# A change to a kernel

A Trainium2 kernel in Tile. Each change is traced through the code before it is run; then its result is given, and at the end why.

## The inputs

From the reference program:

~~~python
D_MODEL = 1024
BATCH = 1
SEQ = 512
DEPTH = 2
WIDTH_A = D_MODEL // 2
HEAD_DIM_A = 64
N_HEADS_A = WIDTH_A // HEAD_DIM_A
DILATED_BRANCHES = ((128, 1), (512, 4), (2048, 16))
ROPE_THETA = 10000.0
WIDTH_R = D_MODEL // 4
N_HEADS_R = 4
V_DIM_R = WIDTH_R // N_HEADS_R
QK_DIM_R = V_DIM_R // 2
RET_CHUNK = 128
WIDTH_G = D_MODEL // 4
N_HEADS_G = 4
V_DIM_G = WIDTH_G // N_HEADS_G
QK_DIM_G = V_DIM_G // 2
GLA_LOW_RANK = 16
GLA_TAU = 16.0
GLA_CHUNK = 64
MIX_WIDTH = WIDTH_A + WIDTH_R + WIDTH_G
PROJ_SIZES = (WIDTH_A, WIDTH_A, WIDTH_A,
              N_HEADS_R * QK_DIM_R, N_HEADS_R * QK_DIM_R, WIDTH_R, WIDTH_R,
              N_HEADS_G * QK_DIM_G, N_HEADS_G * QK_DIM_G, WIDTH_G, WIDTH_G, GLA_LOW_RANK)
PROJ_WIDTH = sum(PROJ_SIZES)
D_FF = 128 * ((8 * D_MODEL // 3 + 127) // 128)
CONV_WIDTH = 3
DEEPNORM_ALPHA = (2 * DEPTH) ** 0.25
DEEPNORM_BETA = (8 * DEPTH) ** -0.25
LN_EPS = 1e-5
HEAD_NORM_EPS = 1e-6
A_WIDTH = 512
A_CONV = 3
B_WIDTH = 512
def setup_inputs(seed=0):
    out = dict(first_inputs(seed))
    for name, value in second_inputs(seed + 1).items():
        if name != "x":
            out[name + "_2"] = value
    return out
def setup_inputs(seed=0):
    import zlib
    import numpy as np
    out = dict(_drawn_inputs(seed))
    spreads = {}
    factors = {'b_alpha': 5.006,
     'mix_scale': 3.635,
     'conv_b': 4.278,
     'ab_conv_b_bias_2': 5.798,
     'ab_ln_g_2': 2.968,
     'ab_ln_b_2': 7.905,
     'diff_lam_2': 2.88,
     'diff_norm_g_2': 3.28,
     'moe_br_g_2': 37.185,
     'moe_br_e_2': 21.751}
    for name, (base, spread) in spreads.items():
        noise = np.random.default_rng([zlib.crc32(name.encode()), seed]).standard_normal(out[name].shape)
        drawn = base * np.exp(spread * noise) if base else spread * noise
        out[name] = jnp.asarray(drawn.astype(out[name].dtype))
    for name, factor in factors.items():
        out[name] = (out[name] * factor).astype(out[name].dtype)
    return out
~~~

## The kernel

This version passes the check below. Parts that the changes do not touch are left out, as marked.

~~~python
import math
from contextlib import ExitStack, nullcontext
from itertools import chain, islice
import numpy as np
import concourse.bacc as _bacc
import concourse.bass as bass
import concourse.tile as tile
from concourse import mybir
from concourse.bass_utils import run_bass_kernel_spmd
F32 = mybir.dt.float32
F32R = mybir.dt.float32r
I32 = mybir.dt.int32
I16 = mybir.dt.int16
U16 = mybir.dt.uint16
BF16 = mybir.dt.bfloat16
U32 = mybir.dt.uint32
AF = mybir.ActivationFunctionType
OP = mybir.AluOpType
AX = mybir.AxisListType
PSUM = bass.MemoryType.PSUM
DRAM = bass.MemoryType.DRAM
T = 512
D = 1024
NT = 4
KD = 8
DFF = 2816
# ... lines 27 to 38 stand in the diff
RND = 12582912.0
NPT = 24
NPP = 3
NP0 = 20
NPD = 5
NPB = 2
def constants():
    f = np.float32
    c = {}
    c["c_ident"] = np.eye(128, dtype=f)
    p = np.arange(128)
    j = np.arange(512)
    sw = np.zeros((128, 128), f)
    sw[p, (p // 32) * 32 + (p % 32 + 16) % 32] = 1.0
    c["c_swap"] = sw
    a, b = p[:, None], p[None, :]
    same = (a // 64) == (b // 64)
    c["c_bt"] = np.stack([((a <= b) & same) / 16.0, ((a > b) & same) / 16.0], 1).astype(f)
    c["c_blk"] = (same / 64.0).astype(f)
    c["c_gmask"] = ((a <= b) & same).astype(np.uint32)
    c["c_bdmask"] = ((p[:, None] // 32) == (np.arange(256)[None, :] // 64)).astype(f)
    d = p[:, None] - (j[None, :] - 384)
    cnt = (d >= 0) * ((d <= 128).astype(np.int64) + (d % 4 == 0) + (d % 16 == 0))
    with np.errstate(divide="ignore"):
        c["c_lnc"] = np.where(cnt > 0, 8.0 * np.log(np.maximum(cnt, 1).astype(np.float64)), NEG).astype(f)
    lg = np.log(1.0 - 2.0 ** (-5.0 - np.arange(4.0)))
    e = j[None, :] - p[:, None]
    dec = np.where(e[None] >= 0, np.exp(lg[:, None, None] * np.maximum(e, 0)[None]), 0.0) * 32 ** -0.5
    c["c_decay"] = np.ascontiguousarray(dec.transpose(1, 0, 2)).astype(f)
    c["c_tri"] = np.stack([(a < b), np.ones_like(a < b)], 1).astype(f)
    c["c_iota"] = np.tile(np.arange(128, dtype=f)[None], (128, 1))
    q = np.arange(64)
    e = q % 32
    pre, left = e < PRE, q >= 32
    key = np.where(pre, -100.0 + 10 * e, e / 64)
    col = np.zeros((128, 24), f)
    col[:64, 0] = -1000.0 * left
    col[:64, 1] = key
    col[:64, 2] = np.where(pre, 0.0, 2.0)
    col[:64, 3] = e
    for jj in range(2):
# ... lines 80 to 86 stand in the diff
    row[:32, 64:96] = 64.0 * np.eye(32)
    row[:, 96:] = 64.0 * np.arange(NB)
    c["c_row"] = row
    c["c_isscale"] = ((np.arange(48) // 8) % 3 == 1).astype(f).reshape(48, 1)
    c["c_desc"] = np.tile(np.concatenate([4.0 - np.arange(4), (32.0 - np.arange(32)) / 64]).astype(f)[None], (128, 1))
    n = np.arange(0, 2048)
    lr = np.log(np.maximum(n, 1).astype(f) / f(16)) / f(math.log(8.0))
    bk = np.where(n < 16, n, np.minimum(16 + (lr * f(16)).astype(np.int32), 31))
    thr = np.array([0] + [int(np.argmax(bk >= b)) for b in range(1, 32)])
    c["c_thr"] = thr[p % 32].astype(f).reshape(128, 1)
    u = np.arange(640)
    dist = 511 - u
    bk = np.where(dist < 16, dist, 15 + (dist[:, None] >= thr[None, 16:]).sum(1))
    c["c_wind"] = np.concatenate([(bk[None] == np.arange(32)[:, None]) & (dist >= 0), np.where(dist >= 0, 0.0, NEG)[None]]).astype(f)
    c["c_cneg"] = np.where(a >= b, 0.0, NEG).astype(f)
    c["c_step"] = np.arange(T, dtype=f)[None]
    c["c_eq4"] = ((p[:, None] // 32) == np.arange(4)[None, :]).astype(f)
    inv = (1.0 / (f(10000.0) ** (np.arange(0, 64, 2, dtype=f) / f(64)))).astype(f)
    ang = (np.arange(T, dtype=f)[:, None] * inv[None, :]).astype(f)
    cr, sr = np.cos(ang).T, np.sin(ang).T
    c["c_ropea"] = np.stack([np.tile(cr, (4, 1)), np.tile(np.concatenate([-sr, sr]), (2, 1))], 1).astype(f)
    inv = (1.0 / (f(10000.0) ** (np.arange(0, 32, 2, dtype=f) / f(32)))).astype(f)
    ang = (np.arange(T, dtype=f)[:, None] * inv[None, :]).astype(f)
    cr = np.concatenate([np.cos(ang).T, np.cos(ang).T])
    sr = np.concatenate([-np.sin(ang).T, np.sin(ang).T])
    c["c_roper"] = np.stack([np.tile(cr, (4, 1)), np.tile(sr, (4, 1))], 1).astype(f)
    return c
def run(gen):
# ... lines 115 to 127 left out
def bcast(ap_row, n):
    return bass.AP(tensor=ap_row.tensor, offset=ap_row.offset, ap=[[0, 128], [1, n]])
# ... lines 130 to 150 left out
class Halves:
# ... lines 152 to 155 left out
    def split(self, engs):
        self.w = [self.K.split(raw[:, :, s * 128:s * 128 + 128], [8, 128], engs[s]) for raw in self.raw for s in range(2)]
    def load(self):
        self.w = []
        for ap in self.cols:
            raw = self.K.load(ap, [8, 256])
            self.w += [self.K.split(raw[:, :, s * 128:s * 128 + 128], [8, 128]) for s in range(2)]
# ... lines 163 to 176 left out
class HybridStart:
# ... lines 178 to 182 left out
    def load(self):
        K = self.K
        self.w = []
        for hf in range(2):
# ... lines 187 to 190 left out
            for q in range(2):
                h, lo = K.split_buf([2, 400])
                K.hilo(h[:, :, :384], lo[:, :, :384], raw[:, q * 2:q * 2 + 2])
                K.hilo(h[:, :, 384:], lo[:, :, 384:], wag[:, q * 2:q * 2 + 2])
                self.w.append((h, lo))
    def tile(self, t):
# ... lines 197 to 200 left out
        for k in range(KD):
            h, lo = self.w[k // 2]
            K.mm3(acc[:, :400], K.xh[:, k, ts], K.xl[:, k, ts], h[:, k % 2], lo[:, k % 2], k == 0, k == KD - 1)
# ... lines 204 to 208 left out
class ModStart:
    lag = 0
    def __init__(self, K, l, hv):
        self.K, self.l, self.hv = K, l, hv
        self.load, self.first, self.fetch, self.split = hv.load, hv.first, hv.fetch, hv.split
    def begin(self, ab, eng=None):
        self.ab = ab
        for i, p in enumerate((1, 0)):
            (eng or self.K.nc.gpsimd).dma_start(ab[:, i], bcast(self.K.mod[self.l][p], D))
# ... lines 218 to 222 left out
class OutProj:
    def __init__(self, K, w, order, scale=None, after=None):
        self.K, self.order, self.scale, self.after = K, order, scale, after
        self.wo = w.rearrange("(k p) n -> p k n", p=128)
        self.ws, self.acc, self.raws, self.ready, self.begun, self.tag = {}, {}, {}, {}, True, None
    def fetch(self, i):
        self.raws[i] = self.K.load(self.wo[:, self.order[i]:self.order[i] + 2], [2, D])
# ... lines 230 to 239 left out
    def weights(self, i):
# ... lines 241 to 243 left out
        for s in range(2):
            self.ws[self.order[i] + s] = self.K.split(raw[:, s], [D])
# ... lines 246 to 261 left out
    def products(self, t, ks, hfs, start, stop):
# ... lines 263 to 267 left out
        for k in ks:
            h, lo = self.ws[k]
            for hf in hfs:
                cs = slice(hf * 512, hf * 512 + 512)
                K.mm3(self.acc[t, hf], K.xh[:, k, ts], K.xl[:, k, ts], h[:, cs], lo[:, cs], start and k == ks[0], stop and k == ks[-1])
# ... lines 273 to 295 left out
class Final:
# ... lines 297 to 299 left out
    def begin(self, ab, eng=None):
        self.g = ab[:, 0:1]
        (eng or self.K.nc.gpsimd).dma_start(self.g[:, 0], bcast(self.K.I["final_norm_g_2"], D))
# ... lines 303 to 305 left out
    def split(self, engs):
        pass
# ... lines 308 to 312 left out
class Kern:
    def __init__(self, ctx, tc, ins, outs, upto=None):
# ... lines 315 to 318 left out
        self.psum = ctx.enter_context(tc.tile_pool(name="psum", bufs=4, space=PSUM))
# ... lines 320 to 327 left out
        self.x = b.tile([128, NT, D], F32, name="x")
# ... lines 329 to 338 left out
        self.dram = ctx.enter_context(tc.tile_pool(name="dram", bufs=1, space=DRAM))
        self.mod = [self.dram.tile([6, D], F32, name="mod%d" % i) for i in range(2)]
# ... lines 341 to 378 left out
    def split(self, src, shape, eng=None):
        h, l = self.split_buf(shape)
        self.hilo(h, l, src, eng)
        return h, l
# ... lines 383 to 399 left out
    def fm_half(self, ps, w, hf):
        ts = slice(hf * 256, hf * 256 + 256)
        for k in range(KD):
            self.mm3(ps[:, ts], w[0][:, k], w[1][:, k], self.xh[:, k, ts], self.xl[:, k, ts], k == 0, k == KD - 1, skip_group_check=True)
# ... lines 404 to 448 left out
    def hybrid(self, l, start):
# ... lines 450 to 453 left out
        else:
            xd = self.dram.tile([T, D], F32, name="xspill%d" % l)
            xsrc = xd.rearrange("(t p) d -> p t d", p=128)
            sc.dma_start(xsrc, self.x)
        with ExitStack() as es:
            pa = es.enter_context(tc.tile_pool(name="attn", bufs=1, reuse_waits="tile"))
# ... lines 460 to 477 left out
            def centered(t, dst, src):
# ... lines 479 to 481 left out
                v.tensor_reduce(m, src, axis=AX.X, op=OP.add)
# ... lines 483 to 487 left out
            def tm_proj(c0, n, dst):
                kper = 2048 // n
                acc = [self.mm("acc") for _ in range(NT)]
                for k0 in range(0, KD, kper):
                    raw = self.load(w_in[:, k0:k0 + kper, c0:c0 + n], [kper, n])
                    for s in range(2):
                        kh = kper // 2
                        h, lo = self.split(raw[:, s * kh:(s + 1) * kh], [kh, n])
                        for t in range(NT):
                            ts = slice(t * 128, (t + 1) * 128)
                            for k in range(kh):
                                kk = k0 + s * kh + k
                                self.mm3(acc[t][:, :n], self.xh[:, kk, ts], self.xl[:, kk, ts], h[:, k], lo[:, k], kk == 0, kk == KD - 1)
# ... lines 501 to 508 left out
            def gla_decays():
# ... lines 510 to 515 left out
                for t in range(NT):
                    ts = slice(t * 128, (t + 1) * 128)
                    nc.tensor.matmul(ps[:, ts], agT[:, ts], wal, start=(t == 0), stop=True, skip_group_check=True)
# ... lines 519 to 526 left out
                for t in range(NT):
                    ts = slice(t * 128, (t + 1) * 128)
                    nc.tensor.matmul(ps[:, ts], la[:, ts], c["c_bt"][:, 0], start=(t == 0), stop=True, skip_group_check=True)
# ... lines 530 to 532 left out
                for t in range(NT):
                    ts = slice(t * 128, (t + 1) * 128)
                    nc.tensor.matmul(ps[:, ts], c["c_bt"][:, 1], la[:, ts], start=(t == 0), stop=True, skip_group_check=True)
# ... lines 536 to 541 left out
            def blocks(c0, n, emit):
                late = None
                for cc in range(0, n, 256):
                    raw = self.load(w_in[:, :, c0 + cc:c0 + cc + 256], [8, 256])
                    for s in range(2):
                        r = emit((cc // 128) + s, self.fm(self.split(raw[:, :, s * 128:(s + 1) * 128], [8, 128])))
# ... lines 548 to 602 left out
            def g_steps():
                sb = [self.mm() for _ in range(4)]
                for t in range(NT):
                    ts = slice(t * 128, (t + 1) * 128)
                    for h in range(4):
                        hs = slice(32 * h, 32 * h + 32)
                        nc.tensor.matmul(sb[h][:, ts], kt[hs, ts], qt[hs, ts], start=(t == 0), stop=True, skip_group_check=True,
# ... lines 610 to 623 left out
                for j in range(2):
                    ps = self.mm("acc")
                    for t in range(NT):
                        ts = slice(t * 128, (t + 1) * 128)
                        for hh in range(2):
                            h = 2 * j + hh
                            nc.tensor.matmul(ps[64 * hh:64 * hh + 64, ts], kv[:, t, 128 + 64 * h:192 + 64 * h], att[:, h, ts],
                                             start=(t == 0), stop=False, skip_group_check=True)
                    for n in range(1, 8):
                        ns = slice(64 * n, 64 * n + 64)
                        nc.tensor.matmul(ps[:, ns], kvm[:, n - 1, 128 * j:128 * j + 128], qt[:, ns], start=False, stop=(n == 7), skip_group_check=True)
# ... lines 635 to 638 left out
            def r_steps():
                acc = [self.mm("acc") for _ in range(2)]
                for k in range(NT):
                    n = 512 - 128 * k
                    sb = [self.mm() for _ in range(4)]
                    for h in range(4):
                        hs = slice(32 * h, 32 * h + 32)
                        nc.tensor.matmul(sb[h][:, :n], kr[hs, k * 128:k * 128 + 128], qr[hs, k * 128:], start=True, stop=True,
# ... lines 647 to 653 left out
                    for h in range(4):
                        hh = h % 2
                        nc.tensor.matmul(acc[h // 2][64 * hh:64 * hh + 64, k * 128:], vr[:, k, 64 * h:64 * h + 64], ps[h][:, :n],
                                         start=(k == 0), stop=(k == NT - 1), skip_group_check=True)
# ... lines 658 to 686 left out
            def pair_pv(j, i, ps, po):
# ... lines 688 to 696 left out
                for k in range(i + 1):
                    for a in range(2):
                        h = 2 * j + a
                        nc.tensor.matmul(po[64 * a:64 * a + 64, qs], va[:, k, 64 * h:64 * h + 64], ps[a][:, k * 128:k * 128 + 128],
                                         start=(i == 0 and k == 0), stop=(i == NT - 1 and k == i), skip_group_check=True)
# ... lines 702 to 749 left out
    def ffn(self, l, nxt):
        nc, tc, I = self.nc, self.tc, self.I
        v, sc, gp = nc.vector, nc.scalar, nc.gpsimd
        with ExitStack() as es:
            pf = es.enter_context(tc.tile_pool(name="ffn", bufs=1, reuse_waits="tile"))
            wk = es.enter_context(tc.tile_pool(name="fwork", bufs=2, reuse_waits="tile"))
            ext = pf.tile([128, 4, 2, 1024], F32R, name="fsplit")
            ext = [(ext[:, i, 0], ext[:, i, 1]) for i in range(4)]
            self.sps = self.sps0 + ext
            ub = pf.tile([128, 6, 512], F32, name="ub")
            self.junk = None
            self.hbufs = [ub[:, 2 * i:2 * i + 2].rearrange("p a b -> p (a b)") for i in range(3)]
            gb = pf.tile([128, 2, D], F32, name="gb")
            gp.dma_start(gb[:, 0], bcast(I["ln1_g"][l], D))
            gp.dma_start(gb[:, 1], bcast(I["ln1_b"][l], D))
            r0 = pf.tile([88, 2, 128], F32, name="cwr")
# ... lines 766 to 785 left out
            gp.dma_start(gb[:, 0], bcast(I["ln2_g"][l], D))
            gp.dma_start(gb[:, 1], bcast(I["ln2_b"][l], D))
            cw = pf.tile([128, 4, 44], F32, name="cw")
# ... lines 789 to 801 left out
            adar = pf.tile([48, 128], F32, name="adar")
            gp.dma_start(adar, I["ada_b_2"][l].rearrange("(a p) -> a p", p=128))
            ng = pf.tile([48, 128], F32, name="ng")
# ... lines 805 to 807 left out
            isc = self.const("c_isscale", [48, 1], F32, pf)
            adac = pf.tile([128, 48], F32, name="adac")
            late = []
            def ada(cb):
# ... lines 812 to 820 left out
                def cols():
                    ps = self.mm()
                    for a in range(4):
                        nc.tensor.matmul(ps[:, a:a + 1], acc[:, a * 128:a * 128 + 128], self.ones, start=(a == 0), stop=True, skip_group_check=True)
# ... lines 825 to 843 left out
            def down_weights(grp):
                ws, nk = [], len(grp)
                for hf in range(2):
                    raw = self.load(wd[:, grp[0]:grp[0] + nk, hf * 512:hf * 512 + 512], [nk, 512])
                    for s in range(nk // 2):
                        ws.append(self.split(raw[:, 2 * s:2 * s + 2], [2, 512]))
# ... lines 850 to 869 left out
            nxt.begin(pf.tile([128, 2, D], F32, name="nab") if l else None)
            early = None if l else self.attn_early(pf)
            todo = None
            for gi, grp in enumerate(groups):
# ... lines 874 to 883 left out
                for j0 in grp[::2] if gi else ():
                    rg, rv = (self.load(a, [8, 256]) for a in columns(j0))
                    for s in range(2):
                        end = j0 + s == grp[-1]
                        cs = slice(s * 128, s * 128 + 128)
                        ug = conv(self.fm(self.split(rg[:, :, cs], [8, 128])), j0 + s, 0)
# ... lines 890 to 897 left out
                        w = self.split(rv[:, :, cs], [8, 128])
# ... lines 899 to 922 left out
    def modulated_steps(self, t, ab):
# ... lines 924 to 933 left out
        nc.vector.tensor_scalar(mv[:, 1:2], mv[:, 0:1], 1.0 / D, 1e-6, op0=OP.mult, op1=OP.add)
# ... lines 935 to 958 left out
    def second(self):
        pool = self.ctx.enter_context(self.tc.tile_pool(name="second", bufs=1))
        self.g = pool.tile([128, D], F32, name="mg")
    def conv_mixers(self, start):
        nc, tc, I = self.nc, self.tc, self.I
        v, sc, gp = nc.vector, nc.scalar, nc.gpsimd
        gp.dma_start(self.g, bcast(self.mod[0][2], D))
        with ExitStack() as es:
            pa = es.enter_context(tc.tile_pool(name="cm", bufs=1, reuse_waits="tile"))
# ... lines 968 to 1019 left out
            def ahead():
# ... lines 1021 to 1024 left out
                if n < 2 * len(chunks):
                    ws.append(self.split(raws[n // 2][:, :, n % 2 * 128:n % 2 * 128 + 128], [8, 128]))
# ... lines 1027 to 1084 left out
    def moe(self, l, op, nxt):
        nc, tc, I = self.nc, self.tc, self.I
        ds, sure = bass.ds, SURE[l]
        v, sc = nc.vector, nc.scalar
        hrow = self.dram.tile([T, D], F32, name="hrow%d" % l)
        xrow = self.dram.tile([T, D], F32, name="xrow%d" % l)
        with ExitStack() as es:
            pa = es.enter_context(tc.tile_pool(name="moe", bufs=1, reuse_waits="tile"))
            gp = nc.gpsimd
            g = self.g
            if op is not None:
                op.prepare()
            xhf, xlf = (z.rearrange("p k t -> p (k t)") for z in (self.xh, self.xl))
            xg = [z[:, 3 * D:].bitcast(F32) for z in (xlf, xhf)]
            keep = pa.tile([128, 4 * NB + 1], F32, name="keep")
            ci, gs, ei, eu = keep[:, :NB].bitcast(I32), keep[:, NB:2 * NB], keep[:1, 2 * NB:3 * NB + 1].bitcast(I32), keep[:1, 3 * NB + 1:].bitcast(I32)
            ys = [pa.tile([128, D], F32, name="y%d" % i) for i in range(2)]
            sg = pa.tile([128, 512], F32, name="sg")
            aT = [pa.tile([128, 2, 4, 128], F32R, name="aT%d" % i) for i in range(2)]
            ext = [pa.tile([128, 2048], F32, name="mring%d" % i) for i in range(NRING)]
            bufs = [b for e in (*ext[:-4], *self.bufs, ext[-1], ext[-3], ext[-4], self.x[:, :2].rearrange("p t d -> p (t d)"),
                                self.x[:, 2:].rearrange("p t d -> p (t d)"), ext[-2]) for b in (e[:, :D], e[:, D:])]
            xT = [b.rearrange("p (k n) -> p k n", n=64) for b in (bufs[-1][:, :512], bufs.pop()[:, 512:])]
            RD = len(bufs)
            ab = ext[-4].rearrange("p (a b) -> p a b", b=D)
            new = Carve(ext[-2])
            self.hbufs, self.junk = [ext[-3][:, :D], ext[-3][:, D:], *ys], [sg.bitcast(BF16)]
            for i, p in enumerate((4, 3)):
                nc.sync.dma_start(ab[:, i], bcast(self.mod[l][p], D))
            W = {}
            regs = {}
            near, far = "o e (p k) n -> p (o e k) n", "o e (k p) n -> p (o e k) n"
            srcs = ((I["moe_w_gate_2"], 2, 512, near), (I["moe_w_up_2"], 2, 512, near), (I["moe_w_down_2"], 1, 1024, far))
# ... lines 1118 to 1129 stand in the diff
                nxt_half = half(s + 1, 0) if s + 1 < len(units) else []
                down = [(s, 2, k) for k in range(4)]
                seq += half(s, 1) + (nxt_half + down if s + 1 < sure else down + nxt_half)
            place = {c: n for n, c in enumerate(seq)}
            def load_chunk(n):
                if n >= len(seq):
                    return
                s, w, ch = seq[n]
                if s < PRE:
                    e, kw = slice(s, s + 1), {}
                else:
                    s = units[s][0]
                    if (s, blk[0]) not in regs:
                        regs[s, blk[0]] = nc.sync.value_load(ei[0:1, s:s + 1], min_val=0, max_val=31)
                    e, kw = ds(regs[s, blk[0]], 1), {"cond": nb[0] > s}
                w, kk, m, rows = srcs[w]
                src = w[l:l + 1, e].rearrange(rows, p=128)
                dst = bufs[n % RD].rearrange("p (a b) -> p a b", b=m)
                nc.sync.dma_start(dst, src[:, ch * kk:ch * kk + kk], **kw)
                W[n] = dst
            nb, blk = [None], [0]
            c = {}
            for n, sh in (("c_tri", [128, 2, 128]), ("c_iota", [128, 128]), ("c_col", [128, 24]), ("c_desc", [128, 36]), ("c_row", [128, 96 + NB])):
                c[n] = new(sh)
                nc.sync.dma_start(c[n], I[n])
            wr = new([128, KD, 36])
            nc.sync.dma_start(wr[:, :, :4], I["moe_wr_g_2"][l].rearrange("(p k) n -> p k n", p=128))
            nc.sync.dma_start(wr[:, :, 4:], I["moe_wr_e_2"][l].rearrange("(p k) n -> p k n", p=128))
# ... lines 1158 to 1174 left out
            def select(t):
# ... lines 1176 to 1178 left out
                v.tensor_reduce(s[:, 0:1], lg[:, t, :4], axis=AX.X, op=OP.max)
                v.scalar_tensor_tensor(r4, lg[:, t, :4], s[:, 0:1], desc[:, :4], op0=OP.is_equal, op1=OP.mult)
                v.tensor_reduce(s[:, 1:2], r4, axis=AX.X, op=OP.max)
# ... lines 1182 to 1192 left out
            hs, lows, rt = {}, {}, {}
# ... lines 1194 to 1199 left out
            def norm(t):
                hs[t] = yield from self.modulated_steps(t, ab)
                sc.dma_start(hrow[t * 128:(t + 1) * 128], hs[t])
            def halves(t):
                hs[t] = h = self.hbufs[self.hn % len(self.hbufs)]
# ... lines 1205 to 1212 left out
                v.tensor_scalar(mv[:, 2:3], mv[:, 0:1], mv[:, 1:2], 1.0 / D, op0=OP.add, op1=OP.mult)
# ... lines 1214 to 1217 left out
                sc.dma_start(hrow[t * 128:(t + 1) * 128], h)
            def turned(t):
                lows[t] = self.make_xT_high(t, hs[t])
            def low(t):
                self.make_xT_low(t, lows[t])
            def router(t):
                rt[t] = ps = self.mm("acc")
                ts = slice(t * 128, (t + 1) * 128)
                for k0 in (0, 4):
                    for k in range(k0, k0 + 4):
                        nc.tensor.matmul(ps[:, :72], self.xh[:, k, ts], wrs[:, k], start=(k == 0), stop=False, skip_group_check=True)
                    for k in range(k0, k0 + 4):
                        nc.tensor.matmul(ps[:, :36], self.xl[:, k, ts], wrs[:, k, :36], start=False, stop=(k == KD - 1), skip_group_check=True)
# ... lines 1231 to 1243 left out
            else:
                ms.enter_context(tc.manual_schedule(engines={mybir.EngineType.PE, mybir.EngineType.SP}))
                acts = {"P": op.tile, "A": add, "N": lambda t: run(norm(t)) if t < NT - 1 else halves(t), "T": turned, "L": low, "R": router,
                        "G": logits, "S": select}
                for a in ORDER.split():
# ... lines 1249 to 1260 left out
            gp.dma_start(g, bcast(self.mod[l][5], D))
# ... lines 1262 to 1264 left out
            def gates():
# ... lines 1266 to 1269 left out
                v.tensor_reduce(z[:, :, 2:3], g3, axis=AX.X, op=OP.add)
# ... lines 1271 to 1275 left out
            px, pc = self.mm(), self.mm()
            for t in range(NT):
                nc.tensor.matmul(pc[:nv, 0:1], m34[:, t], trib[:, 1, 0:1], start=(t == 0), stop=(t == NT - 1))
            for t in range(NT):
                nc.tensor.matmul(px[:, :32], trib[:, 1], m34[:, t, :32], start=(t == 0), stop=(t == NT - 1), skip_group_check=True)
            nc.tensor.matmul(p4, trib[:, 0], m34[:, :, :32], start=True, stop=False, skip_group_check=True)
            for u in range(1, NT):
                nc.tensor.matmul(p4[:, u:], trib[:, 1], m34[:, :NT - u, :32], start=False, stop=(u == NT - 1), skip_group_check=True)
            col, row = c["c_col"], c["c_row"]
# ... lines 1285 to 1288 left out
            v.scalar_tensor_tensor(km, pc[:nv, 0:1], 64.5, col[:nv, 1:2], op0=OP.is_gt, op1=OP.subtract)
            v.scalar_tensor_tensor(k3, px[:, None, :32].to_broadcast(b2), 64.5, row[:, :64].rearrange("p (a e) -> p a e", e=32),
                                   op0=OP.is_gt, op1=OP.subtract)
            v.scalar_tensor_tensor(km, pc[:nv, 0:1], 128.5, km, op0=OP.is_gt, op1=OP.add)
            v.scalar_tensor_tensor(k3, px[:, None, :32].to_broadcast(b2), 128.5, k3, op0=OP.is_gt, op1=OP.add)
            v.tensor_scalar(n, pc[:nv, 0:1], 31.5, 1.0 / 64, op0=OP.add, op1=OP.mult)
            v.tensor_scalar(kx[:, PRE:], kr[:nv, PRE:32], km, None, op0=OP.is_gt)
            v.tensor_scalar(n, n, RND, RND, op0=OP.add, op1=OP.subtract)
            v.tensor_reduce(rank, kx[:, PRE:], axis=AX.X, op=OP.add)
            v.tensor_tensor(kc, km, col[:nv, 0:1], op=OP.add)
            v.tensor_scalar(m2, rank, BIG[0] - 0.5, col[:nv, 2:3], op0=OP.is_lt, op1=OP.mult)
            v.tensor_scalar(m, rank, sum(BIG) - 0.5, col[:nv, 2:3], op0=OP.is_lt, op1=OP.mult)
            v.tensor_scalar(ordb[:, :nv], kr[:nv], kc, 64.0, op0=OP.is_lt, op1=OP.mult)
            v.scalar_tensor_tensor(m, m, col[:nv, 20:21], m2, op0=OP.add, op1=OP.add)
# ... lines 1303 to 1310 left out
            nc.tensor.matmul(p4, nbk, ordb[:, None, :32].to_broadcast([nv, NT, 32]), start=False, stop=True, skip_group_check=True)
            nc.tensor.matmul(px[:, 32:96], nbk, ordb[:, nv:], start=False, stop=True, skip_group_check=True)
            nc.tensor.matmul(px[:nv, 96:97], ordb[:, :nv], nbk[:, 0:1], start=False, stop=True, skip_group_check=True)
# ... lines 1314 to 1318 left out
            v.tensor_tensor(p4, p4, mk, op=OP.add)
            first = px[:nv, 96:97]
            v.scalar_tensor_tensor(end, nbk[:, 0:1], 64.0, first, op0=OP.mult, op1=OP.add)
            ge, io = new([nv, NB], BF16), row[:nv, 96:]
            v.tensor_scalar(ge, io, first, None, op0=OP.is_ge)
            v.scalar_tensor_tensor(ge, io, end, ge, op0=OP.is_lt, op1=OP.mult)
            pi = self.mm()
            nc.tensor.matmul(pi[0:1, :NB], dlb, ge, start=True, stop=True, skip_group_check=True)
            nc.tensor.matmul(pi[0:1, NB:NB + 1], nbk[:, 0:1], trib[:nv, 1, 0:1], start=False, stop=True, skip_group_check=True)
            scratch = self.mm()
            for _ in range(9):
                nc.tensor.matmul(scratch, self.xh[:, 0, :128], self.xh[:, 0], start=True, stop=True)
            od = new([128, 2, NT, 32])
            v.tensor_tensor(od, oh, p4[:, None].to_broadcast([128, 2, NT, 32]), op=OP.mult)
            d8 = new([128, 3, 8])
            v.tensor_reduce(d8[:, 0].rearrange("p (j t) -> p j t", t=NT), od, axis=AX.X, op=OP.add)
            v.tensor_scalar(d8[:, 1], d8[:, 0], -31.5, 1.0 / 64, op0=OP.add, op1=OP.mult)
            v.tensor_scalar(d8[:, 1], d8[:, 1], RND, RND, op0=OP.add, op1=OP.subtract)
            v.scalar_tensor_tensor(d8[:, 2], d8[:, 1], -64.0, d8[:, 0], op0=OP.mult, op1=OP.add)
            v.tensor_copy(ei, pi[0:1, :NB + 1])
            A = sg[:, :256].bitcast(BF16).rearrange("p (i n) -> p i n", n=64)
            new0 = Carve(ys[0])
            B = new0([128, 8, 2, NB], BF16)
            eq, Bg = new0([128, 8, NB], BF16), new0([128, 8, NB], BF16)
            full = [128, 8, NB]
            v.tensor_tensor(eq, c["c_iota"][:, None, :NB].to_broadcast(full), d8[:, 1, :, None].to_broadcast(full), op=OP.is_equal)
            v.tensor_tensor(A, c["c_iota"][:, None, :64].to_broadcast([128, 8, 64]), d8[:, 2, :, None].to_broadcast([128, 8, 64]), op=OP.is_equal)
            for a in range(2):
# ... lines 1347 to 1364 stand in the diff
                nc.tensor.matmul(ps[0:1, 2 * NB:3 * NB], trib[:, 1, 0:1], eq[:, i], start=False, stop=(i == 7), skip_group_check=True)
            v.tensor_copy(eu, ps[0:1, 2 * NB:3 * NB])
            def weights():
                gates()
                g8 = gt.rearrange("p j t o -> p (j t) o")
                gp3 = new([128, 3, 8, 1], BF16)
                ps = self.mm()
                for a, b in enumerate((Bg, B[:, :, 0], B[:, :, 1])):
                    v.tensor_copy(gp3[:, a], g8)
                    if a < 2:
                        v.tensor_tensor(g8, g8, gp3[:, a], op=OP.subtract)
                    v.tensor_tensor(b, eq, gp3[:, a].to_broadcast(full), op=OP.mult)
                    for i in range(8):
                        for h in range(2):
                            nc.tensor.matmul(ps[64 * h:64 * h + 64, :NB - h], A[:, i], b[:, i, h:], start=(i + a == 0), stop=(i == 7 and a == 2),
                                             skip_group_check=True)
                for h in range(2):
                    hs = slice(64 * h, 64 * h + 64)
                    v.tensor_copy(gs[hs, :NB - h], ps[hs, :NB - h])
            ms.close()
            nb[0] = nc.values_load(ei[0:1, NB:NB + 1], min_val=0, max_val=NB)
            upper = {}
            def pieces(i):
                if i < len(blocks):
                    b, n = blocks[i]
                    if blk[0]:
                        yield slice(0, 64), ci[:64, b:b + 1]
                        return
# ... lines 1393 to 1395 left out
                    with tc.If(upper[c] > least) as more:
                        yield slice(0, 2 * small), ci[:2 * small, b:b + 1]
                    with more.Else():
                        yield slice(0, small), ci[:small, b:b + 1]
            def fetch(i):
                for r, z in pieces(i):
                    gp.indirect_dma_start(out=xg[i % 2][r], out_offset=None, in_=hrow[:, :], in_offset=bass.IndirectOffsetOnAxis(ap=z, axis=0),
                                          bounds_check=T - 1, oob_is_err=False)
            def scatter(i):
                for r, z in pieces(i):
                    gp.indirect_dma_start(out=xrow[:, :], in_=ys[i % 2][r], in_offset=None, out_offset=bass.IndirectOffsetOnAxis(ap=z, axis=0),
                                          bounds_check=T - 1, oob_is_err=False, compute_op=OP.add)
            def rows(i):
                return [z[:, i % 3 * D:i % 3 * D + D].rearrange("p (k n) -> p k n", n=128) for z in (xhf, xlf)]
            banks = [self.mm("acc") for _ in range(4)] + [self.mm("mm") for _ in range(4)]
            free, turns = banks[:6], banks[6:]
            def bank():
                return free.pop(0)
            def transposes(cols, n):
                ps = turns.pop(0)
                turns.append(ps)
                for k, z in enumerate(cols):
                    nc.tensor.transpose(ps[:, k * n:k * n + n], z[:n], self.ident[:n, :n])
                return ps[:, :len(cols) * n].rearrange("p (k n) -> p k n", n=n)
            def hidden():
                return [sg[:, k * 128:k * 128 + 128] for k in range(4)]
            def narrow(s):
                return len(units[s][1]) == 1 and units[s][1][0][1] == 1
            def turn(i):
                if blocks[i][1] == 1:
                    sc.activation(xT[i % 2], transposes([every(xg[i % 2], k) for k in range(KD)], 64), AF.Copy)
                else:
                    xgh, xgl = rows(i)
                    for hf in range(2):
                        ks = slice(hf * 4, hf * 4 + 4)
                        self.hilo(xgh[:, ks], xgl[:, ks], transposes([every(xg[i % 2], hf * 4 + k) for k in range(4)], 128))
                fetch(i + 2)
            def turns_of(s):
                i = index[units[s][1][0][0]]
# ... lines 1435 to 1443 stand in the diff
                if h == 0:
                    G[s] = [[bank() for _ in range(1 if narrow(s) else 2)] for _ in parts]
                for q in (2 * h, 2 * h + 1):
                    n = [place[s, w, q] for w in range(2)]
                    if narrow(s):
                        x, p = xT[index[parts[0][0]] % 2], G[s][0][0]
                        for k in range(2):
                            kk = 2 * q + k
                            for w in range(2):
# ... lines 1453 to 1459 stand in the diff
                                    kk = 2 * q + k
                                    self.mm3(p[w], xgh[:, kk], xgl[:, kk], hi[:, k], lo[:, k], kk == 0, kk == KD - 1)
                    for i in n:
                        load_chunk(i + RD)
            def compute_narrow(s, more):
                (b, _), = units[s][1]
                i0 = index[units[s][1][0][0]]
                p = G[s][0][0]
                sc.activation(sg[:64], p[64:], AF.Silu)
                v.tensor_tensor(sg[:64], sg[:64], p[:64], op=OP.mult)
                free.append(p)
                if more:
                    products(s + 1, 0)
                pT = xT[i0 % 2][:, :4]
                sc.activation(pT, transposes(hidden(), 64), AF.Copy)
                py = bank()
                for k in range(4):
                    i = place[s, 2, k]
                    for hf in range(2):
                        nc.tensor.matmul(py[64 * hf:64 * hf + 64], pT[:, k], W[i][:, 0, hf * 512:hf * 512 + 512], start=k == 0, stop=k == 3,
                                         skip_group_check=True)
                    load_chunk(i + RD)
                y = ys[i0 % 2]
                v.scalar_tensor_tensor(y[:64, :512], py[:64], gs[:64, b:b + 1], g[:64, :512], op0=OP.mult, op1=OP.mult)
                sc.activation(y[:64, 512:], py[64:], AF.Copy)
                v.scalar_tensor_tensor(y[:64, 512:], y[:64, 512:], gs[:64, b:b + 1], g[:64, 512:], op0=OP.mult, op1=OP.mult)
                free.append(py)
                scatter(i0)
            def compute_wide(s, more):
                parts = units[s][1]
                i0 = index[parts[0][0]]
                for j in range(len(parts)):
                    sc.activation(sg, G[s][j][0], AF.Silu)
                    v.tensor_tensor(sg, sg, G[s][j][1], op=OP.mult)
                    free.extend(G[s][j])
                    if more and j == 0:
                        products(s + 1, 0)
                    self.hilo(aT[j][:, 0], aT[j][:, 1], transposes(hidden(), 128))
# ... lines 1498 to 1504 stand in the diff
                            cs = slice(hf * 512, hf * 512 + 512)
                            self.mm3(py[j][hf], aT[j][:, 0, k], aT[j][:, 1, k], h[:, cs], lo[:, cs], k == 0, k == 3)
                for j, (b, _) in enumerate(parts):
                    y = ys[(i0 + j) % 2]
                    for hf in range(2):
                        cs = slice(hf * 512, hf * 512 + 512)
                        v.scalar_tensor_tensor(y[:, cs], py[j][hf], gs[:, b:b + 1], g[:, cs], op0=OP.mult, op1=OP.mult)
                    free.extend(py[j])
                    scatter(i0 + j)
            def compute(s):
                if s >= sure:
                    turns_of(s)
                    products(s, 0)
                more = s + 1 < sure
                if more:
                    turns_of(s + 1)
                products(s, 1)
                (compute_narrow if narrow(s) else compute_wide)(s, more)
            es.enter_context(tc.manual_schedule(engines={mybir.EngineType.PE}))
            weights()
            fetch(1)
            for n in range(RD - 1, RD):
                load_chunk(n)
            turn(0)
            products(0, 0)
            for s in range(sure):
                compute(s)
            def rest(s):
                blk[0] = s + 1
                with tc.If(nb[0] > units[s][0]):
                    compute(s)
                    if s + 1 < len(units):
# ... lines 1537 to 1550 left out
            nxt.begin(ext[k // 2].rearrange("p (a b) -> p a b", b=D), sc)
# ... lines 1552 to 1557 left out
            for t in range(NT):
                if t == 2:
                    self.need(0)
                    nxt.split((v, gp))
# ... lines 1562 to 1577 left out
    def debug_begin(self, s):
        with self.tc.tile_pool(name="dbg", bufs=1) as pool:
            t = pool.tile([128, 3, D], F32, name="dbgt")
# ... lines 1581 to 1590 left out
    def bias_tables(self, posk):
# ... lines 1592 to 1594 left out
        with ExitStack() as es:
            pa = es.enter_context(tc.tile_pool(name="bt", bufs=1))
# ... lines 1597 to 1614 left out
            for a in range(4):
                nc.scalar.dma_start(pq[32 * a:32 * a + 32, :], bass.AP(tensor=pos.tensor, offset=pos.offset + a, ap=[[0, 32], [4, 128]]))
# ... lines 1617 to 1636 left out
    def attn_early(self, pa):
        nc, I, v, gp = self.nc, self.I, self.nc.vector, self.nc.gpsimd
# ... lines 1639 to 1651 left out
        gp.dma_start(pi[:, 128:129], bass.AP(tensor=pos.tensor, offset=pos.offset, ap=[[0, 4], [1, 1]]))
        hi, lo = [pa.tile([4, 130], F32, name="pf%d" % i) for i in range(2)]
# ... lines 1654 to 1658 left out
        def step():
# ... lines 1660 to 1665 left out
            for a in range(2):
                v.tensor_tensor(lm[:, 2 * a], lm[:, 2 * a], lm[:, 2 * a + 1], op=OP.mult)
                v.tensor_reduce(self.la[:, a:a + 1], lm[:, 2 * a], axis=AX.X, op=OP.add)
            v.tensor_scalar(self.dg, self.dg, 1.0 - li, None, op0=OP.mult)
            self.pos_parts(hi, lo, pi)
            z = slice(0, 128)
            v.scalar_tensor_tensor(hi[:, z], hi[:, z], hi[:, 128:129], lo[:, z], op0=OP.subtract, op1=OP.add)
            v.scalar_tensor_tensor(hi[:, z], hi[:, z], lo[:, 128:129], st, op0=OP.subtract, op1=OP.is_equal)
            v.tensor_reduce(lo[:, 129:130], hi[:, z], axis=AX.X, op=OP.min)
            gp.dma_start(fl[:, :4], lo[:, 129:130])
            v.tensor_reduce(fl[:, 4:5], fl[:, :4], axis=AX.X, op=OP.min)
# ... lines 1677 to 1681 left out
    def pos_parts(self, hi, lo, pi):
        n = pi.shape[1]
        self.nc.vector.tensor_copy(hi, pi.bitcast(I16).rearrange("p (n two) -> p n two", two=2)[:, :, 1])
        self.nc.vector.tensor_scalar(hi, hi, 65536.0, None, op0=OP.mult)
        self.nc.vector.tensor_copy(lo, pi.bitcast(U16).rearrange("p (n two) -> p n two", two=2)[:, :, 0])
    def attn_mixers(self, start):
        nc, tc, I = self.nc, self.tc, self.I
        v, sc, gp = nc.vector, nc.scalar, nc.gpsimd
        li = 0.8 - 0.6 * math.exp(-0.3)
        with ExitStack() as es:
# ... lines 1692 to 1708 left out
            h, lo = self.split_buf([8, 128])
            for c0, n, src in ((0, 8, raw[:, :, 32:]), (8, 24, raw[:, :, :24])):
                self.hilo(h[:, :, c0:c0 + n], lo[:, :, c0:c0 + n], src)
            r3 = [z[:, :, 32:].rearrange("p k (a b) -> p k a b", b=32) for z in (h, lo)]
# ... lines 1713 to 1715 left out
            ps = self.fm((h, lo))
# ... lines 1717 to 1720 left out
            nc.sync.dma_start(self.g, bcast(self.mod[1][2], D))
# ... lines 1722 to 1730 left out
    def attn_core(self, general, w_in, qi, ki, wi, wt, identb, la, dg, on):
        nc, tc, I = self.nc, self.tc, self.I
        v, sc, gp = nc.vector, nc.scalar, nc.gpsimd
        nm = "amg" if general else "amf"
        with ExitStack() as es:
            pk = es.enter_context(tc.tile_pool(name=nm + "k", bufs=1))
            if general:
                ki32 = pk.tile([128, 512], I32, name="ki32")
                pos = I["positions_2"]
                gp.dma_start(ki32, bass.AP(tensor=pos.tensor, offset=pos.offset, ap=[[0, 128], [1, 512]]))
# ... lines 1741 to 1750 left out
            pa = es.enter_context(tc.tile_pool(name=nm, bufs=1))
# ... lines 1752 to 1756 left out
            def blocks(c0, n, dst):
                for i in range(0, n, 2):
                    raw = self.load(w_in[:, :, c0 + i * 128:c0 + i * 128 + 256], [8, 256])
                    for s in range(2):
                        ps = self.fm(self.split(raw[:, :, s * 128:s * 128 + 128], [8, 128]))
                        sc.activation(dst[i + s], ps, AF.Copy)
                        yield 1
            def tokens(c0, dst):
                acc = [self.mm("acc") for _ in range(NT)]
                for k0 in (0, 4):
                    raw = self.load(w_in[:, k0:k0 + 4, c0:c0 + 512], [4, 512])
                    for s in range(2):
                        h, lo = self.split(raw[:, 2 * s:2 * s + 2], [2, 512])
                        for t in range(NT):
                            ts = slice(t * 128, t * 128 + 128)
                            for k in range(2):
                                kk = k0 + 2 * s + k
                                self.mm3(acc[t], self.xh[:, kk, ts], self.xl[:, kk, ts], h[:, k], lo[:, k], kk == 0, kk == KD - 1)
# ... lines 1775 to 1777 left out
            def indexer(t):
# ... lines 1779 to 1787 left out
                for h4 in range(2):
                    sb = [self.mm() for _ in range(4)]
                    for h in range(4):
                        hs = slice(32 * h, 32 * h + 32)
                        nc.tensor.matmul(sb[h][:, :n], qi[hs, h4, ts], ki[hs, :n], start=True, stop=True, tile_position=(32 * h, 0))
# ... lines 1793 to 1833 left out
            turn = [h for hs in heads for h in hs]
            tab = {}
            def table(m):
                if not general and m < len(turn):
                    b = wk.tile([128, 512], F32, name="bt", tag="bt", bufs=2 if general else 4)
                    w = self.wtab[turn[m]]
                    gp.dma_start(b, bass.AP(tensor=w.tensor, offset=w.offset + 127, ap=[[639, 128], [1, 512]]))
# ... lines 1841 to 1886 left out
            def values(j, t, ps, po):
# ... lines 1888 to 1891 left out
                for p, dgn in ps:
                    pt = self.mm("acc")
                    for k in range(n // 128):
# ... lines 1895 to 1897 left out
                        else:
                            nc.tensor.matmul(pt[:, ks], p[:, ks], dgn, start=(k == 0), stop=True, skip_group_check=True)
# ... lines 1900 to 1902 left out
                for k in range(n // 128):
                    kw = dict(start=(t == 0 and k == 0), stop=(t == NT - 1 and k == n // 128 - 1), skip_group_check=True)
# ... lines 1905 to 1967 left out
            units = chain(tokens(2856, vd), tokens(1024, vc), blocks(1832, 2, cols(qd, 0, 2)), blocks(2344, 2, cols(kd, 0, 2)),
# ... lines 1969 to 1972 left out
            if general:
                for z in (units, bg):
                    run(z)
            else:
                zip_run(units, bg, 2.9, drain=False)
# ... lines 1978 to 1990 left out
def emit(ctx, tc, ins, outs, upto=None, start=None):
    K = Kern(ctx, tc, ins, outs, upto)
    hs = [HybridStart(K, l) for l in range(2)]
# ... lines 1994 to 2000 left out
    steps = [("", lambda: K.hybrid(0, hs[0])), ("ln2_0", lambda: K.ffn(0, hs[1])), ("", lambda: K.hybrid(1, hs[1])),
# ... lines 2002 to 2006 left out
    if on:
        K.stat = es.enter_context(tc.tile_pool(name="stat", bufs=4))
        hs[0].begin()
        K.load_x()
        hs[0].load()
        hs[0].first()
# ... lines 2013 to 2030 left out
def kernel(**inputs):
# ... lines 2032 to 2039 left out
    out = nc.dram_tensor("out_0_dram", (1, T, D), F32, kind="ExternalOutput").ap()
# ... lines 2041 to 2045 left out
~~~

## The check

Each version is built for the chip and then run in the instruction-level simulator with its race detector on. The run must end, and the outputs must be finite and agree with the reference within bounds. A version can fail by a data race, a semaphore race, a deadlock, NaN or inf, wrong values, a read of memory that it has not written, or a refusal by the build. The simulator fills memory that was never written with NaN and refuses most reads of bytes that still belong to an earlier tile. Tile gives a tile its slot at its first write; tiles of one tag take their slots in the order in which the code first writes them, while other ready work may be reordered; a deadlock over slots is found when the kernel is built.

## Change 1, to the kernel above

~~~diff
--- before.py
+++ after.py
@@ -27,12 +27,12 @@
 NFF = 22
 ALPHA = 4.0 ** 0.25
 NEG = -1.0e30
-NB = 60
+NB = 57
 NRING = 10
-SURE = 26, 28
+SURE = 26, 29
 PRE = 3
 BIG = 2, 2
-SPREAD = 3, 9, 11, 13
+SPREAD = 6, 12, 9, 15
 OOB = 2048
 AHEAD = 2
 ORDER = "P0 A0 N0 P1 T0 A1 L0 N1 P2 R0 T1 A2 G0 L1 N2 S0 P3 R1 T2 N3 L2 G1 S1 R2 G2 S2 T3 L3 R3 G3 S3"
@@ -80,7 +80,7 @@
         for t in range(NT):
             col[:, 4 + NT * jj + t] = (t * 128 + p) // 8 - OOB // 8
             col[:, 12 + NT * jj + t] = p % 8
-    col[:64, 20] = np.where(pre, 2.0, 0.0)
+    col[:64, 20] = np.where(pre, 1.0, 0.0)
     c["c_col"] = col
     row = np.zeros((128, 96 + NB), f)
     row[:, :64] = key + 1000.0 * left
@@ -1118,12 +1118,12 @@
             def half(s, h):
                 return [(s, w, 2 * h + q) for q in range(2) for w in range(2)]
             seq = half(0, 0)
-            b0 = 2 * PRE + 4 * BIG[0]
-            bigs = [(b, ((b, 2), (b + 2, 2))) for b in range(2 * PRE, b0, 4)] + [(b, ((b, 2),)) for b in range(b0, b0 + 2 * BIG[1], 2)]
+            b0 = PRE + 4 * BIG[0]
+            bigs = [(b, ((b, 2), (b + 2, 2))) for b in range(PRE, b0, 4)] + [(b, ((b, 2),)) for b in range(b0, b0 + 2 * BIG[1], 2)]
             units = [(b, ((b, 1),)) for b in range(b0 + 2 * BIG[1], NB)]
             for b, at in zip(bigs, SPREAD):
                 units.insert(at, b)
-            units = [(2 * s, ((2 * s, 2),)) for s in range(PRE)] + units
+            units = [(s, ((s, 1),)) for s in range(PRE)] + units
             blocks = [b for _, u in units for b in u]
             index = {b: i for i, (b, _) in enumerate(blocks)}
             for s in range(len(units)):
@@ -1347,18 +1347,17 @@
                 v.tensor_tensor(B[:, :, a], eq, c["c_col"][:, 4 + 8 * a:12 + 8 * a, None].to_broadcast(full), op=OP.mult)
             ps = self.mm()
             pc, pf = ps[:, :2 * NB].rearrange("p (a b) -> p a b", b=NB), ps[:, 3 * NB:3 * NB + 2]
-            for h in range(2):
-                for i in range(8):
-                    nc.tensor.matmul(pf[64 * h:64 * h + 64], A[:, i], B[:, i, :, h], start=(i == 0), stop=(i == 7), skip_group_check=True)
+            for i in range(8):
+                nc.tensor.matmul(pf[:64], A[:, i], B[:, i, :, 0], start=(i == 0), stop=(i == 7), skip_group_check=True)
             cf = new([128, NB])
-            v.tensor_scalar(cf[:, 0:1], pf[:, 0:1], 8.0, float(OOB), op0=OP.mult, op1=OP.add)
-            v.tensor_tensor(ci[:, 0:1], pf[:, 1:2], cf[:, 0:1], op=OP.add)
-            gp.indirect_dma_start(out=xg[0], out_offset=None, in_=hrow[:, :], in_offset=bass.IndirectOffsetOnAxis(ap=ci[:, 0:1], axis=0),
+            v.tensor_scalar(cf[:64, 0:1], pf[:64, 0:1], 8.0, float(OOB), op0=OP.mult, op1=OP.add)
+            v.tensor_tensor(ci[:64, 0:1], pf[:64, 1:2], cf[:64, 0:1], op=OP.add)
+            gp.indirect_dma_start(out=xg[0][:64], out_offset=None, in_=hrow[:, :], in_offset=bass.IndirectOffsetOnAxis(ap=ci[:64, 0:1], axis=0),
                                   bounds_check=T - 1, oob_is_err=False)
             for h in range(2):
                 hs = slice(64 * h, 64 * h + 64)
                 for i in range(8):
-                    nc.tensor.matmul(pc[hs, :, 1:NB - h], A[:, i], B[:, i, :, 1 + h:], start=False, stop=(i == 7), skip_group_check=True)
+                    nc.tensor.matmul(pc[hs, :, 1:NB - h], A[:, i], B[:, i, :, 1 + h:], start=(i == 0 and h == 1), stop=(i == 7), skip_group_check=True)
                 v.tensor_scalar(cf[hs, 1:NB - h], pc[hs, 0, 1:NB - h], 8.0, float(OOB), op0=OP.mult, op1=OP.add)
                 v.tensor_tensor(ci[hs, 1:NB - h], pc[hs, 1, 1:NB - h], cf[hs, 1:NB - h], op=OP.add)
             for i in range(8):
@@ -1435,9 +1434,6 @@
                 for j in range(len(units[s][1])):
                     turn(i + j)
             G = {}
-            def split_eng(s, w, q):
-                if (s, w) == (0, 0):
-                    return gp
             def products(s, h):
                 parts = units[s][1]
                 m = nc.tensor.matmul
@@ -1453,7 +1449,7 @@
                                 m(p[64 - 64 * w:128 - 64 * w], x[:, kk], W[n[w]][:, k], start=kk == 0, stop=kk == KD - 1, skip_group_check=True)
                     else:
                         for w in range(2):
-                            hi, lo = self.split(W[n[w]], [2, 512], split_eng(s, w, q))
+                            hi, lo = self.split(W[n[w]], [2, 512])
                             for p, (b, _) in zip(G[s], parts):
                                 xgh, xgl = rows(index[b])
                                 for k in range(2):
@@ -1498,7 +1494,7 @@
                 py = [[bank() for _ in range(2)] for _ in parts]
                 for k in range(4):
                     i = place[s, 2, k]
-                    h, lo = self.split(W[i][:, 0], [D], split_eng(s, 2, k))
+                    h, lo = self.split(W[i][:, 0], [D])
                     load_chunk(i + RD)
                     for j in range(len(parts)):
                         for hf in range(2):
~~~

### Trace

1. Hunks in order.
 - Constants: `NB` 60→57, `SURE` 26,28→26,29, `SPREAD` 3,9,11,13→6,12,9,15. These resize `keep`, `c_row`, `cf`, `ge`, `B`, `eq`, `Bg` and the unit table.
 - `col[:64, 20]`: 2→1 blocks held for each of the first three experts.
 - Unit table: the first three units become `(s, ((s, 1),))`, and `b0` starts at `PRE`.
 - Index build: `pf` is computed on partitions 0-63 only, the first gather takes 64 rows, and the `pc` matmuls set `start` at h=1, i=0.
 - `split_eng` is removed and its two calls lose an argument.

2. Unit table by hand. `b0 = 3 + 8 = 11`. `bigs` is (3: 3,5), (7: 7,9), (11: 11) and (13: 13). Narrow units run over range(15, 57), 42 of them, as range(18, 60) gave before. Inserting at 6, 12, 9, 15 in turn moves the second big from 12 to 13, so the final places are 6, 9, 13, 15. After the three prefix units they are 9, 12, 16, 18. There are 49 units, with a narrow one between any two wide ones. Blocks 0..56 are each covered once.

3. Do the routing constants agree with the table? `m` is `col 20` plus the two rank terms: 1 for the first three, 4 for the top two others, 2 for the next two. The sum is 3 + 8 + 4 = 15, which is `b0 + 2 * BIG[1]`. The fixed part and the table agree.

4. Can 42 overflow blocks run out? There are 512 tokens with two choices (`od` is `[128, 2, NT, 32]`), so 1024 assignments. The sum of ceil(c/64) over 32 experts is at most 16 + 31.5, so 47. With all experts used, the three fixed and four big ones absorb at least 7, leaving 40. With the three first experts empty, the sum is at most 44 and the bigs absorb 4: again 40. So nb ≤ 55, within 57.

5. Conditional units. For s ≥ 19 the block is s + 8, so the `rest` part begins at block 34 (l=0) or 37 (l=1) and rises by one. `If(nb[0] > units[s][0])` therefore stays monotone, and all big units lie before it. A sure unit past nb does only waste work: its row indices are out of bounds and `bounds_check` with `oob_is_err=False` drops them.

6. Written bits in the index bank. The Trainium skill's PSUM page says a `first_mm` matmul clears bits over the whole bank on the quadrants it writes. `pf[:64]` with i=0 clears quadrants 0-1 only, where the old loop also cleared 2-3. Does the upper half accumulate onto stale data? For h=1 the new `start=(i == 0 and h == 1)` clears quadrants 2-3 and overwrites columns 1..55 of both planes; i=1..7 add. For h=0, columns 1..56 were cleared by `pf`'s start, so i=0 overwrites. `ps[0:1, 2 * NB:3 * NB]` lies in quadrant 0, columns 114-170, cleared and untouched since; `pf` holds 171-172. All sums are right.

7. Shapes there: h=0 output 1:57 is 56 wide against `B[..., 1:]`, 56; h=1 output 1:56 is 55 against `B[..., 2:]`, 55. Partition starts are 0 and 64 on the output side.

8. `ci[64:, 0]` is no longer written. Who reads it? Upper rows of `ci[:, b]` belong to two-block parts, whose b is now 3, 5, 7, 9, 11 or 13. Block 0 is one block; the `blk[0]` branch takes 64 rows. The lines setting `small` and `least` are left out; narrow blocks already go through them in the passing code, and column 0 is now such a block. `gs[64:, 0]` is still written.

9. `xg[0][64:]` is not gathered at first. A later wide transpose reads 128 rows of it. Those bytes are columns of `xlf`, written by the low-part step and read by `router`, so they are finite stale rows. Such rows go only to output rows that are not scattered.

10. Unit 0 is now narrow, so `turn(0)` writes `xT[0]`, which is `ext[-2][:, 1024:1536]`. `new = Carve(ext[-2])` keeps the tables there. Is a table still needed? `weights()` is called before `turn(0)`; the later code reads `gs`, `ci`, `eu`, `ei` in `keep`, plus `g` and `sg`. The reads precede the write in code order in one tile, so the tracked WAR wait holds the activation. `load_chunk(RD - 1)` reuses the lower half in the same place.

11. Weights for unit 0: `seq` keeps its shape, 4 + 12 chunks per unit, and chunks with s < 3 still take the static expert slice without `nb`. The first non-static chunk stays at 32. `place` consumption (`products(s,1)`, `products(s+1,0)`, down) matches for narrow as for wide.

12. PSUM banks: six free. Narrow then double: 1 taken, returned, 4 taken for the next, 1 for `py`, leaving 1. In the double: 2 returned, 1 taken for the narrow successor, 2 returned, 4 for `py`, leaving 1. `free` never empties. `weights()` writes its `mm` tile before any bank of that tag and releases it at the copy to `gs`, so the fourth bank's slot comes free without a cycle.

13. `xT` and rows: consecutive narrow units have indices of opposite parity, so `pT` and the next `turn` use different halves. Doubles use rows i % 3, clear of `xg` at 3D.

14. Odd `NB`. `ge = new([nv, NB], BF16)` is 57 elements, 114 bytes, not whole fp32 words. Does `Carve` cut it short? Its body is left out, so no finding rests on it. `B` (912 elements) and `eq`, `Bg` (456 each) are even and total 912 words of `ys[0]`'s 1024. Slices such as `eq[:, 1]` start at byte 114, a multiple of 2, which the SBUF page's element-size start rule permits.

15. `split_eng` removal: the printed callers both drop it, and `split` has `eng=None`. The shared-engine choice only changes who writes the split.

16. Weighing: no printed line yields a fault. The riskiest new access is the upper half of the index bank, closed by `start=(i == 0 and h == 1)`; next is the early `xT[0]` write, closed by `weights()` preceding `turn(0)`. The residual doubt is the odd bf16 carve, where a build refusal would come first. The version is expected to pass.

Verdict before the run: it passes the check (chance of passing: 80 in 100).

### Result

The version passed the check. It also gave the right result on a Trainium2 chip.

## Why change 1 passed

A near version read memory that it had not written, or went out of bounds:

~~~text
RuntimeError: Attempt to read data for psum tensor mm_11158 (id: 611) accessed memory that's potentially conflicting with
  - mm_11091 (line 350, 
~~~

From that version to this one:

~~~diff
--- before.py
+++ after.py
@@ -1358,5 +1358,5 @@
                 hs = slice(64 * h, 64 * h + 64)
                 for i in range(8):
-                    nc.tensor.matmul(pc[hs, :, 1:NB - h], A[:, i], B[:, i, :, 1 + h:], start=False, stop=(i == 7), skip_group_check=True)
+                    nc.tensor.matmul(pc[hs, :, 1:NB - h], A[:, i], B[:, i, :, 1 + h:], start=(i == 0 and h == 1), stop=(i == 7), skip_group_check=True)
                 v.tensor_scalar(cf[hs, 1:NB - h], pc[hs, 0, 1:NB - h], 8.0, float(OOB), op0=OP.mult, op1=OP.add)
                 v.tensor_tensor(ci[hs, 1:NB - h], pc[hs, 1, 1:NB - h], cf[hs, 1:NB - h], op=OP.add)
~~~

The likeliest break was the upper half of the index bank. Before the change, the `pf` loop over both h issued a `start` on partitions 0-63 and again on 64-127. After it, only `pf[:64]` with `start=(i == 0)` runs first. By the Trainium skill's PSUM page, a starting matmul clears the written bits of its whole 2 KiB bank, but only on the quadrants it writes: here 0 and 1. Quadrants 2 and 3 would keep the bits that earlier matmuls left.

In the passing version `start=(i == 0 and h == 1)` clears quadrants 2-3, so the first upper product overwrites columns 1 to 55 of both planes and i=1..7 add to it. At h=0 no start is needed, since the `pf` start already cleared quadrants 0-1; a second one there would clear the bits of `pf`'s columns too.

The near version has `start=False` there and differs in nothing else. Its message refuses a read through `mm_11158` of memory that may still conflict with `mm_11091`; likely the h=1 accumulation reading an earlier tile's bytes in the same bank, though the message does not name the instruction. On a chip such a product would add stale sums to row indices wherever bits are set; not run.

The trace in hindsight. The forecast was right. Step 6 decided it: it found that `pf[:64]` clears quadrants 0-1 only and closed the upper half with the new `start`, the very line whose absence failed in the near version.

One count is false. Step 11 says "4 + 12 chunks per unit"; the last of the 49 units has an empty `nxt_half` and adds 8, so `seq` holds 4 + 48 × 12 + 8 = 588. Nothing rests on it.

The pass settles the doubt of step 14 over the odd bf16 `Carve`: the build accepted it. Steps 8, 9 and 15 rested partly on left-out lines (`small` and `least`, the low-part step, the body of `hilo`); step 12's slot release was argued without the builder's lines.

To carry over. When a change narrows the partitions of the matmul that starts a PSUM bank, check that each quadrant later written with `start=False` still gets its own starting matmul first.
